# A change to a kernel

A Trainium2 kernel in raw Bass. Each change is traced through the code before it is run; then its result is given, and at the end why.

## The inputs

From the reference program:

~~~python
D_MODEL = 1024
BATCH = 1
SEQ = 256
DEPTH = 2
RMS_EPS = 1e-6
CHUNK = 128
A_HEADS = 4
A_HEAD_DIM = D_MODEL // 8
A_WIDTH = A_HEADS * A_HEAD_DIM
B_GROUP = 16
B_WIDTH = D_MODEL // 2
B_GROUPS = B_WIDTH // B_GROUP
B_STATE = 64
DT_MIN = 1e-3
DT_MAX = 1e-1
AB_IN = 2 * A_WIDTH + B_WIDTH
AB_OUT = A_WIDTH + B_WIDTH
C_HEADS = 8
QK_NOPE = 128
QK_ROPE = 64
V_HEAD = 128
Q_LORA = 384
KV_LORA = 256
C_IN = Q_LORA + KV_LORA + QK_ROPE
ROPE_THETA = 10000.0
Q_BLOCK = 128
D_FF = 2816
N_EXPERTS = 8
TOP_K = 2
D_FF_EXPERT = 3584
MOE_BLOCK = 128
kernel_name = "hybrid_sgu_s5_mla_moe_encoder"
~~~

The reference program's inputs, by name, type and shape:

~~~text
x: float32 [1, 256, 1024]
c: float32 [1, 1024]
ada_w: float32 [2, 1024, 6144]
ada_b: float32 [2, 6144]
norm_mix_g: float32 [2, 1024]
norm_ffn_g: float32 [2, 1024]
final_g: float32 [1024]
ab_w_in: float32 [1, 1024, 1536]
sgu_v_g: float32 [1, 4, 128]
sgu_w_s: float32 [1, 4, 128, 128]
sgu_b_s: float32 [1, 4, 128]
s5_lam_re: float32 [1, 2, 32, 64]
s5_lam_im: float32 [1, 2, 32, 64]
s5_log_dt: float32 [1, 2, 32]
s5_b_re: float32 [1, 2, 32, 64, 16]
s5_b_im: float32 [1, 2, 32, 64, 16]
s5_c_re: float32 [1, 2, 32, 16, 64]
s5_c_im: float32 [1, 2, 32, 16, 64]
s5_d: float32 [1, 512]
s5_w_glu: float32 [1, 512, 512]
ab_w_out: float32 [1, 1024, 1024]
ffn_w1: float32 [1, 1024, 2816]
ffn_w3: float32 [1, 1024, 2816]
ffn_w2: float32 [1, 2816, 1024]
mla_w_in: float32 [1, 1024, 704]
mla_q_norm_g: float32 [1, 384]
mla_kv_norm_g: float32 [1, 256]
mla_w_uq: float32 [1, 384, 1536]
mla_w_ukv: float32 [1, 256, 2048]
mla_w_o: float32 [1, 1024, 1024]
moe_w_router: float32 [1, 1024, 8]
moe_w1: float32 [1, 8, 1024, 3584]
moe_w3: float32 [1, 8, 1024, 3584]
moe_w2: float32 [1, 8, 3584, 1024]
~~~

## The kernel

This version passes the check below. Parts that the changes do not touch are left out, as marked.

~~~python
import concourse.bass as bass
from concourse import mybir
from contextlib import ExitStack
F32 = mybir.dt.float32
I32 = mybir.dt.int32
ALU = mybir.AluOpType
ACT = mybir.ActivationFunctionType
AX = mybir.AxisListType
P = 128
D, T = 1024, 256
KD, TT = D // P, T // P
EPS = 1e-6
HEADS_A = 4
STATE, GROUPS = 64, 32
QUADS = 4
S5_TILES = 32
BATCHES = S5_TILES // 2
F_DENSE = 2816 // P
HEADS, QT, KVT = 8, 3, 2
SCALE = (128 + 64) ** -0.5
E_N = 8
F_CHUNKS = 3584 // 512
SUB = 64
SUBS = T // SUB
SLOTS, ITEM = 7, 4096
TWO_PI = 6.283185307179586
ROUND = 12582912.0
OFF = 4096.0
SIZES = ([8 * 512] * 4 + [8 * 512] * 3 + [8 * 512] * 20 + [4 * 512] + [8 * 512] * 2
# ... lines 30 to 32 left out
I_MOE = 55
MOE_ITEMS = 3 * F_CHUNKS
COLS = {}
def _cols(table, spec):
    at = 0
    for name, n in spec:
        table[name] = (at, at + n)
        at += n
    return at
N_KEEP = _cols(COLS, [("c", 8), ("ada_b", 96), ("g_mix", 16), ("g_ffn", 16), ("g_fin", 8), ("g_sgu", 4),
                      ("d_skip", 4), ("g_q", 3), ("g_kv", 2), ("half_pi", 1), ("ident", P), ("step", 8), ("down", 8)])
COLS_A = {}
N_A = _cols(COLS_A, [("c_re", S5_TILES * 32), ("c_im", S5_TILES * 32),
                     ("lam_re", 32), ("lam_im", 32), ("log_dt", 32), ("w_s", 512), ("b_s", 512), ("iota", T)])
COLS_C = {}
N_C = _cols(COLS_C, [("cos", T), ("sin", T), ("rot", P)])
COLS_D = {}
N_D = _cols(COLS_D, [("router", 64), ("slot", SUBS * P), ("tri", P)])
def trunk(nc, x_in, keep_in, a_in, b_in, c_in, d_in, pre_in, moe_in, out, upto=4):
    ctx = ExitStack()
    with ctx:
        def sb(name, shape, dt=F32):
            return ctx.enter_context(nc.sbuf_tensor(name, shape, dt))
        def sem(name):
            return ctx.enter_context(nc.semaphore(name))
# ... lines 58 to 69 left out
        ARENA = 17008
        arena = sb("arena", [P, ARENA])
        psum = ctx.enter_context(nc.psum_tensor("psum", [P, 8, 512], F32))
        bank = [psum[:, i, :] for i in range(8)]
        def kp(name):
            a, b = COLS[name]
            return keep[:, a:b]
        ident = kp("ident")
        class Phase:
            def __init__(self):
                self.at = 0
            def cut(self, *shape):
                n = 1
                for s in shape:
                    n *= s
                v = arena[:, self.at:self.at + n]
                self.at += n
                assert self.at <= ARENA, self.at
                if len(shape) == 2:
                    v = v.rearrange("p (a b) -> p a b", a=shape[0])
                if len(shape) == 3:
                    v = v.rearrange("p (a b c) -> p a b c", a=shape[0], b=shape[1])
                return v
        ph = Phase()
        pa = ph.cut(N_A)
        def ka(name):
            a, b = COLS_A[name]
            return pa[:, a:b]
# ... lines 98 to 121 left out
        ph = Phase()
        silu_f = ph.cut(4, T)
        act_f = ph.cut(4, T)
        ph = Phase()
# ... lines 126 to 142 left out
        ph = Phase()
# ... lines 144 to 146 left out
        h_tok = ph.cut(TT, D)
        pick = ph.cut(SUBS, TT, SUB)
        g_pick = ph.cut(SUBS, TT, P)
        spread = ph.cut(SUBS, 2 * T)
        hg = ph.cut(SUBS, KD, SUB)
        silu_e = ph.cut(SUBS, 256)
        act_e = ph.cut(SUBS, 256)
        act_t = ph.cut(SUBS, 256)
        ye = ph.cut(SUBS, 512)
        y_moe = ph.cut(KD, T)
        rt = ph.cut(14, TT, E_N)
        logit, is1, key, one1, rest, one2, taken, off_taken, gate_a, gate_b = (rt[:, i] for i in range(10))
        cnt, over, upto_e = (rt[:, i, 0, :] for i in (10, 11, 12))
        pos = ph.cut(TT, E_N + 1)
        gate = ph.cut(TT, E_N + 1)
        top = ph.cut(4, TT)
        gates = ph.cut(5, TT)
        plan = ph.cut(SUBS, E_N + 1)
        plan_int = ctx.enter_context(nc.sbuf_tensor("plan_int", [1, SUBS, E_N + 1], I32))
        x_in_s, keep_s, pa_s, pc_s, pd_s = (sem(n) for n in ("x_loaded", "keep_loaded", "a_loaded", "c_loaded", "d_loaded"))
        item_in = [sem(f"item_in{i}") for i in range(SLOTS)]
        items_used = sem("items_used")
        act_own, dve_own, pool_own = sem("act_own"), sem("dve_own"), sem("pool_own")
        cs_ready, ones_ready = sem("cs_ready"), sem("ones_ready")
        sq_ready, ss_ready, var_ready, rstd_ready, xn_ready, h_act, h_dve = (
            sem(n) for n in ("sq_ready", "ss_ready", "var_ready", "rstd_ready", "xn_ready", "h_act", "h_dve"))
        row_ready, row_copied = sem("row_ready"), sem("row_copied")
        col_ready, col_used, mod_ready = sem("col_ready"), sem("col_used"), sem("mod_ready")
        b_loaded = [sem("b_loaded0"), sem("b_loaded1")]
        uvb_ready, uvb_act = sem("uvb_ready"), sem("uvb_act")
        rev_ready = sem("rev_ready")
        vvar_ready, vstd_ready, v_ready = sem("vvar_ready"), sem("vstd_ready"), sem("v_ready")
        s_ready, s_used = sem("s_ready"), sem("s_used")
        exps_ready, angle_ready, sc1_ready = sem("exps_ready"), sem("angle_ready"), sem("sc1_ready")
        turn_ready, tab_ready = sem("turn_ready"), sem("tab_ready")
        cmat_ready = sem("cmat_ready")
        vw_ready, vw_used, xs_ready, c_done, yq_ready, tab_used = (
            sem(n) for n in ("vw_ready", "vw_used", "xs_ready", "c_done", "yq_ready", "tab_used"))
        gelu_ready, glu_ready, sig_ready, ab_ready = (sem(n) for n in ("gelu_ready", "glu_ready", "sig_ready", "ab_ready"))
        proj_ready, x_updated = sem("proj_ready"), sem("x_updated")
        up_ready, silu_ready, actf_ready, down_done = (sem(n) for n in ("up_ready", "silu_ready", "actf_ready", "down_done"))
        z_ready, z_act, zsq_ready, zss_ready, zvar_ready, zstd_ready, lat_ready = (
            sem(n) for n in ("z_ready", "z_act", "zsq_ready", "zss_ready", "zvar_ready", "zstd_ready", "lat_ready"))
        rk_done, rq_done, qk_mm, qk_act, qk_dve, rope_ready = (
            sem(n) for n in ("rk_done", "rq_done", "qk_mm", "qk_act", "qk_dve", "rope_ready"))
        score_ready, max_ready, exp_ready, probs_ready, pt_mm, pt_ready, o_mm, o_ready = (
            sem(n) for n in ("score_ready", "max_ready", "exp_ready", "probs_ready", "pt_mm", "pt_ready", "o_mm", "o_ready"))
        logit_mm, taken_ready, pos_mm, gexp_ready, gdiff_ready, plan_ready, route_ready = (
            sem(n) for n in ("logit_mm", "taken_ready", "pos_mm", "gexp_ready", "gdiff_ready", "plan_ready", "route_ready"))
        tok_mm, tok_act, tok_dve = sem("tok_mm"), sem("tok_act"), sem("tok_dve")
        def sems(name):
            return [sem(f"{name}{i}") for i in range(SUBS)]
        pick_ready, hg_mm, hg_ready, g_ready, spread_mm, spread_ready = (
            sems(n) for n in ("pick_ready", "hg_mm", "hg_ready", "g_ready", "spread_mm", "spread_ready"))
        e_up, e_silu, e_act, e_turned, e_copied, e_down, ye_ready, back_mm, y_added = (
            sems(n) for n in ("e_up", "e_silu", "e_act", "e_turned", "e_copied", "e_down", "ye_ready", "back_mm", "y_added"))
        y_whole = sem("y_whole")
        stored = sem("stored")
        block = ctx.enter_context(nc.Block())
        ADA_OF = [(4 + b + b // 4, 2 if b % 4 == 3 else 1) for b in range(BATCHES)]
        SS_BANK = [2, 4, 0, 6, 0]
        N_NORM = {1: 1, 2: 2, 3: 3, 4: 4}[upto]
        def job_out(job):
            if job < 4:
                return qn[:, 2 * job:2 * job + 2, :]
            if job < 6:
                return qr[:, 2 * (job - 4):2 * (job - 4) + 2, :]
            if job < 10:
                return kn[:, 2 * (job - 6):2 * (job - 6) + 2, :]
            return vv[:, (job - 10) // 2, ((job - 10) % 2) * 512:((job - 10) % 2) * 512 + 512]
        def plan_of(eng, b):
            return (eng.value_load(plan_int[0:1, 0, bass.ds(b, 1)], min_val=1, max_val=SUBS),
                    [b] + [eng.value_load(plan_int[0:1, s, bass.ds(b, 1)], min_val=0, max_val=E_N) for s in range(1, SUBS)])
        def for_subs(eng, of, body):
            n_subs, n = of
            def rest_of(s):
                with eng.If(n_subs > s):
                    body(s, n[s])
                    if s + 1 < SUBS:
                        rest_of(s + 1)
            body(0, n[0])
            rest_of(1)
        def u_bank(c, s):
            return 2 if s == 1 else c % 2
        TURN_BANK, GATHER_BANK, SUM_BANK, BACK_BANK = 3, 1, 4, (3, 2, 3, 2)
        @block.sync
        def _(eng):
# ... lines 234 to 243 left out
            if upto == 4:
                def expert_items(e, b):
                    for m in range(MOE_ITEMS):
                        i = I_MOE + m
                        eng.wait_ge(items_used, b * MOE_ITEMS + (i - SLOTS + 1))
                        eng.dma_start(ring[:, i % SLOTS, :], moe_in[e, m]).then_inc(item_in[i % SLOTS], 16)
                expert_items(0, 0)
                with eng.Fori(1, E_N) as b:
                    expert_items(b, b)
            eng.wait_ge(h_dve, N_NORM + 1)
# ... lines 254 to 256 left out
        def _(eng):
            own = [0]
            def link(ins):
                own[0] += 1
                ins.then_inc(pool_own, 1)
                eng.wait_ge(pool_own, own[0])
# ... lines 263 to 265 left out
            for b in range(BATCHES):
# ... lines 267 to 275 left out
                link(ins)
                link(eng.tensor_scalar(whole, part, ROUND, ROUND, ALU.add, ALU.subtract))
                if b >= 2:
                    eng.wait_ge(tab_ready, b - 1)
                eng.tensor_tensor(turn[:, b % 2], part, whole, ALU.subtract).then_inc(turn_ready, 1)
                eng.wait_ge(turn_ready, b + 1)
            if upto >= 3:
# ... lines 283 to 288 left out
        def _(eng):
            own = [0]
            def link(ins):
                own[0] += 1
                ins.then_inc(act_own, 1)
                eng.wait_ge(act_own, own[0])
            def copy_row(a):
                eng.wait_ge(row_ready, a + 1)
                if a >= 2:
                    eng.wait_ge(col_ready, a - 1)
                eng.activation(row[:, a % 2, :], bank[a % 2][:, 0:P], ACT.Copy).then_inc(row_copied, 1)
            def norm(n, final=False):
                if n == 0:
                    eng.wait_ge(x_in_s, 16)
                else:
                    eng.wait_ge(x_updated, KD * n)
                eng.activation(sq[:, :, :], x[:, :, :], ACT.Square).then_inc(sq_ready, 1)
                if n == 0:
                    return
                norm_root(n)
                norm_apply(n, final)
            def norm_root(n):
                eng.wait_ge(var_ready, n + 1)
                eng.activation(rstd[:, :], var[:, :], ACT.Sqrt).then_inc(rstd_ready, 1)
            def norm_apply(n, final=False):
                if final:
                    return
                eng.wait_ge(xn_ready, n + 1)
                eng.wait_ge(mod_ready, 1 + (n > 0))
                sh = (n // 2) * 48 + (n % 2) * 24
                for k in range(0, KD, 2):
                    ins = eng.activation(h[:, k, :], sq[:, k, :], ACT.Identity, bias=mod[:, sh + k:sh + k + 1],
                                         scale=gain[:, n, k:k + 1])
                ins.then_inc(h_act, 1)
            eng.wait_ge(keep_s, 16)
            link(eng.activation(cs[:, :], kp("c"), ACT.Silu))
            eng.activation(cs_rows[:, :, :], cs[:, :].unsqueeze(2).to_broadcast([P, KD, 32]), ACT.Copy).then_inc(cs_ready, 1)
            norm(0)
# ... lines 327 to 336 left out
            link(eng.activation(tmp_b, th, ACT.Abs))
            eng.activation(c1, tmp_b, ACT.Sin, bias=kp("half_pi"), scale=-TWO_PI).then_inc(exps_ready, 1)
            def tables(b):
                eng.wait_ge(turn_ready, b + 1)
                if b >= 2:
                    eng.wait_ge(tab_used, b - 1)
                link(eng.activation(tab_s[:, b % 2], turn[:, b % 2], ACT.Sin, scale=TWO_PI))
                link(eng.activation(turn[:, b % 2], turn[:, b % 2], ACT.Abs))
                eng.activation(tab_c[:, b % 2], turn[:, b % 2], ACT.Sin, bias=kp("half_pi"), scale=-TWO_PI)\
                    .then_inc(tab_ready, 1)
# ... lines 347 to 411 left out
            if upto == 4:
# ... lines 413 to 418 left out
                def gathered(s, n):
                    eng.wait_ge(hg_mm[s], n + 1)
                    eng.activation(hg[:, s], bank[GATHER_BANK].rearrange("p (a b) -> p a b", a=KD), ACT.Copy)\
                        .then_inc(hg_ready[s], 1)
                for_subs(eng, plan_of(eng, 0), gathered)
                with eng.Fori(0, E_N) as b:
                    now, then = plan_of(eng, b), plan_of(eng, b + 1)
                    def silu(s, n, c):
                        eng.wait_ge(e_up[s], n * F_CHUNKS + c + 1)
                        eng.activation(silu_e[:, s, :], bank[u_bank(c, s)][:, 0:256], ACT.Silu).then_inc(e_silu[s], 1)
                    def spread_out(s, n):
                        eng.wait_ge(spread_mm[s], n + 1)
                        eng.activation(spread[0:64, s, 0:T], bank[SUM_BANK + s][0:64, 0:T], ACT.Copy)
                        eng.activation(spread[64:128, s, T:2 * T], bank[SUM_BANK + s][64:128, 0:T], ACT.Copy)\
                            .then_inc(spread_ready[s], 1)
                    def turned(s, n, c):
                        eng.wait_ge(e_turned[s], n * F_CHUNKS + c + 1)
                        eng.activation(act_t[:, s, :], bank[TURN_BANK][:, 0:256], ACT.Copy).then_inc(e_copied[s], 1)
                    for_subs(eng, now, lambda s, n: silu(s, n, 0))
                    for_subs(eng, now, spread_out)
                    for c in range(F_CHUNKS - 1):
                        def both(s, n):
                            turned(s, n, c)
                            silu(s, n, c + 1)
# ... lines 443 to 447 left out
        def _(eng):
            own = [0]
            def link(ins):
                own[0] += 1
                ins.then_inc(dve_own, 1)
                eng.wait_ge(dve_own, own[0])
            def norm(n, final=False):
                eng.wait_ge(ss_ready, n + 1)
                link(eng.tensor_scalar(var[:, :], bank[SS_BANK[n]][:, 0:T], 1.0 / D, EPS, ALU.mult, ALU.add))
                eng.reciprocal(var[:, :], var[:, :]).then_inc(var_ready, 1)
                if n == 0:
                    return
                norm_apply(n, final)
# ... lines 461 to 474 left out
            def make_gain(n):
                sc = (n // 2) * 48 + (n % 2) * 24 + 8
                g = kp("g_mix" if n % 2 == 0 else "g_ffn")[:, (n // 2) * 8:(n // 2) * 8 + 8]
                return eng.scalar_tensor_tensor(gain[:, n, :], mod[:, sc:sc + 8], 1.0, g, ALU.add, ALU.mult)
            def residual(count, gate_at, base_bank, ready, done):
                for m in range(KD):
                    eng.wait_ge(ready, done(m))
                    eng.scalar_tensor_tensor(x[:, m, :], bank[base_bank + m // 2][:, (m % 2) * T:(m % 2) * T + T],
                                             mod[:, gate_at + m:gate_at + m + 1], x[:, m, :], ALU.mult, ALU.add)\
                        .then_inc(x_updated, 1)
            def take_columns(a):
                eng.wait_ge(col_ready, a + 1)
                eng.tensor_tensor(mod[:, 4 * a:4 * a + 4], bank[a % 2][:, P:2 * P:32], kp("ada_b")[:, 4 * a:4 * a + 4],
                                  ALU.add).then_inc(col_used, 1)
                eng.wait_ge(col_used, a + 1)
# ... lines 490 to 502 left out
            link(eng.tensor_scalar(whole_th, th, ROUND, ROUND, ALU.add, ALU.subtract))
            eng.tensor_tensor(th, th, whole_th, ALU.subtract).then_inc(angle_ready, 1)
            def output_matrices():
                eng.wait_ge(exps_ready, 2)
# ... lines 507 to 530 left out
                link(eng.tensor_tensor(c_im, c_im, frb, ALU.mult))
                eng.scalar_tensor_tensor(c_im, c_im, -1.0, w2, ALU.mult, ALU.subtract).then_inc(cmat_ready, 1)
                eng.wait_ge(cmat_ready, 1)
            def norm_v():
                eng.wait_ge(uvb_act, 6)
                vsq = sq[:, 0:4, :].rearrange("p a (b c) -> p (a b) c", c=P)
                v8 = va.rearrange("p a (b c) -> p (a b) c", c=P)
                link(eng.tensor_tensor(vsq, v8, v8, ALU.mult))
                link(eng.tensor_reduce(vstat, vsq, AX.X, ALU.add))
                link(eng.tensor_scalar(vstat, vstat, 1.0 / P, EPS, ALU.mult, ALU.add))
                eng.reciprocal(vstat, vstat).then_inc(vvar_ready, 1)
                eng.wait_ge(vstd_ready, 1)
                eng.tensor_tensor(v8, v8, vstat.unsqueeze(2).to_broadcast([P, 8, P]), ALU.mult).then_inc(v_ready, 1)
# ... lines 544 to 548 left out
            def gating():
                for g in range(HEADS_A):
                    eng.wait_ge(s_ready, g // 2 + 1)
                    src = bank[6 + g // 2][:, (g % 2) * T:(g % 2) * T + T].rearrange("p (a b) -> p a b", a=TT)
                    dst = s_tmp[:, g % 2, :].rearrange("p (a b) -> p a b", a=TT)
                    link(eng.scalar_tensor_tensor(dst, src, kp("g_sgu")[:, g:g + 1],
                                                  b_s[:, g, :].unsqueeze(1).to_broadcast([P, TT, P]), ALU.mult, ALU.add))
                    ins = eng.tensor_tensor(ab[:, g, :], ua[:, g, :], s_tmp[:, g % 2, :], ALU.mult)
                    link(ins)
                eng.sem_inc(s_used, 1)
            def combine(q):
                eng.wait_ge(c_done, 4 * (q + 1))
                yb = bank[6 + q % 2]
                link(eng.scalar_tensor_tensor(ab[:, 4 + q, :], ub[:, q, :], kp("d_skip")[:, q:q + 1], yb[:, 0:T],
                                              ALU.mult, ALU.add))
                eng.tensor_tensor(ab[:, 4 + q, :], ab[:, 4 + q, :], yb[:, T:2 * T][:, ::-1], ALU.add).then_inc(yq_ready, 1)
                eng.wait_ge(yq_ready, q + 1)
            for b in range(BATCHES):
# ... lines 567 to 579 left out
                eng.tensor_tensor(zr, zr, t1, ALU.add)
                link(eng.tensor_tensor(zi, zi, t2, ALU.subtract))
                for i, t in enumerate(tiles):
                    m = mag[:, t:t + 1].to_broadcast([P, T])
# ... lines 584 to 589 left out
                link(eng.tensor_tensor(t2, zi, s, ALU.mult))
                link(eng.tensor_tensor(xre[:, b % 2], t1, t2, ALU.subtract))
                eng.tensor_tensor(t1, zr, s, ALU.mult)
                eng.tensor_tensor(t2, zi, c, ALU.mult).then_inc(tab_used, 1)
# ... lines 594 to 610 left out
            link(make_gain(3))
            eng.sem_inc(mod_ready, 1)
            eng.wait_ge(glu_ready, 2)
            for i in range(2):
# ... lines 615 to 628 left out
            if upto >= 3:
# ... lines 630 to 639 left out
                for k in range(QT + KVT):
                    g = kp("g_q")[:, k:k + 1] if k < QT else kp("g_kv")[:, k - QT:k - QT + 1]
                    ins = eng.scalar_tensor_tensor(z[:, k, :], z[:, k, :], g, rstd2[:, int(k >= QT), :], ALU.mult, ALU.mult)
                ins.then_inc(lat_ready, 1)
# ... lines 644 to 648 left out
                for i in range(2):
# ... lines 650 to 653 left out
                    link(eng.tensor_tensor(qr[:, 2 * i:2 * i + 2, :], rope_tmp[:, 0:2, :], rope_tmp[:, 2:4, :], ALU.add))
                eng.sem_inc(rope_ready, 1)
                for hd in range(HEADS + 2):
                    if hd < HEADS:
# ... lines 658 to 672 left out
                        eng.tensor_copy(att[:, g, :], bank[4 + g % 2][:, 0:T]).then_inc(o_ready, 1)
                residual(3, 64, 0, proj_ready, lambda m: KD + m + 1)
                norm(3, upto == 3)
            if upto == 4:
                eng.wait_ge(pd_s, 16)
                for i in range(1, 4, 2):
                    eng.wait_ge(tok_mm, i + 1)
                    eng.tensor_copy(h_tok[:, i // 2, (i % 2) * 512:(i % 2) * 512 + 512], bank[i][:, :]).then_inc(tok_dve, 1)
                eng.memset(spread, 0.0)
                eng.memset(y_moe, 0.0).then_inc(y_whole, 1)
                eng.wait_ge(logit_mm, 1)
                b3 = [P, TT, E_N]
                down = kp("down").unsqueeze(1).to_broadcast(b3)
                def wide(v):
                    return v.unsqueeze(2).to_broadcast(b3)
                link(eng.tensor_copy(logit, bank[4][:, 0:16].rearrange("p (a b) -> p a b", a=TT)))
                def best(src, m, first):
                    link(eng.tensor_reduce(top[:, m, :], src, AX.X, ALU.max))
                    link(eng.tensor_tensor(is1, src, wide(top[:, m, :]), ALU.is_equal))
                    link(eng.tensor_tensor(key, is1, down, ALU.mult))
                    link(eng.tensor_reduce(top[:, m + 1, :], key, AX.X, ALU.max))
                    link(eng.tensor_tensor(first, key, wide(top[:, m + 1, :]), ALU.is_equal))
                best(logit, 0, one1)
                link(eng.scalar_tensor_tensor(rest, one1, -3.0e38, logit, ALU.mult, ALU.add))
                best(rest, 2, one2)
                eng.tensor_tensor(taken, one1, one2, ALU.add).then_inc(taken_ready, 1)
                eng.tensor_tensor(gates[:, 0, :], top[:, 2, :], top[:, 0, :], ALU.subtract).then_inc(gdiff_ready, 1)
                eng.wait_ge(taken_ready, 1)
                eng.tensor_scalar(off_taken, taken, -OFF, OFF, ALU.mult, ALU.add)
                eng.memset(pos[:, :, E_N:E_N + 1], OFF)
                eng.memset(gate[:, :, E_N:E_N + 1], 0.0)
                eng.memset(plan, 1.0)
                eng.wait_ge(pos_mm, 1)
                link(eng.tensor_copy(cnt, bank[5][:, 16:24]))
                link(eng.tensor_tensor(pos[:, :, 0:E_N], bank[5][:, 0:16].rearrange("p (a b) -> p a b", a=TT), off_taken, ALU.add))
                for sub in range(1, SUBS):
                    link(eng.tensor_scalar(over, cnt, float(SUB * sub), None, ALU.is_gt))
                    link(eng.tensor_tensor(plan[:, 0, 0:E_N], plan[:, 0, 0:E_N], over, ALU.add))
                    link(eng.tensor_tensor_scan(upto_e, kp("step"), over, 0.0, ALU.mult, ALU.add))
                    link(eng.tensor_tensor(plan[:, sub, 0:E_N], upto_e, over, ALU.subtract))
                eng.tensor_copy(plan_int[0:1, :, :], plan[0:1, :, :]).then_inc(plan_ready, 1)
                eng.wait_ge(plan_ready, 1)
                def pick_of(e):
                    def body(s, n):
                        for i in range(TT):
                            ins = eng.tensor_scalar(pick[:, s, i, :], slot_no[:, s * P:s * P + SUB],
                                                    pos[:, i, bass.ds(e, 1)], None, ALU.is_equal)
                        ins.then_inc(pick_ready[s], 1)
                    return body
                for_subs(eng, plan_of(eng, 0), pick_of(0))
# ... lines 723 to 727 left out
                link(eng.tensor_tensor(gate_b, one2, wide(gates[:, 4, :]), ALU.mult))
                link(eng.tensor_tensor(gate[:, :, 0:E_N], gate_a, gate_b, ALU.add))
                with eng.Fori(0, E_N) as b:
                    now, then = plan_of(eng, b), plan_of(eng, b + 1)
                    def gated_pick(s, n):
                        for i in range(TT):
                            ins = eng.tensor_scalar(g_pick[:, s, i, :], slot_no[:, s * P:(s + 1) * P], pos[:, i, bass.ds(b, 1)],
                                                    gate[:, i, bass.ds(b, 1)], ALU.is_equal, ALU.mult)
                        ins.then_inc(g_ready[s], 1)
                    def product(s, n, c):
                        eng.wait_ge(e_silu[s], n * F_CHUNKS + c + 1)
                        eng.tensor_tensor(act_e[:, s, :], silu_e[:, s, :], bank[u_bank(c, s)][:, 256:512], ALU.mult)\
                            .then_inc(e_act[s], 1)
                    for_subs(eng, now, gated_pick)
                    for c in range(F_CHUNKS):
                        for_subs(eng, now, lambda s, n: product(s, n, c))
                    for_subs(eng, then, pick_of(b + 1))
                    def sum_out(s, n):
                        eng.wait_ge(e_down[s], n + 1)
                        eng.tensor_copy(ye[:, s, :], bank[SUM_BANK + s]).then_inc(ye_ready[s], 1)
                    def add_back(s, n):
                        for i in range(4):
                            eng.wait_ge(back_mm[s], n * 4 + i + 1)
                            two = y_moe.rearrange("p (a b) c -> p b a c", a=2)[:, i]
                            eng.tensor_tensor(two, two, bank[BACK_BANK[i]].rearrange("p (a b) -> p a b", a=2), ALU.add)\
                                .then_inc(y_added[s], 1)
                        eng.wait_ge(y_added[s], n * 4 + 4)
                    for_subs(eng, now, sum_out)
                    for_subs(eng, now, add_back)
                    eng.sem_inc(y_whole, 1)
                for m in range(KD):
                    eng.scalar_tensor_tensor(x[:, m, :], y_moe[:, m, :], mod[:, 88 + m:89 + m], x[:, m, :],
                                             ALU.mult, ALU.add).then_inc(x_updated, 1)
                norm(4, True)
        @block.tensor
        def _(eng):
            def item(i, k):
                eng.wait_ge(item_in[i % SLOTS], 16 * (i // SLOTS + 1))
                n = SIZES[i]
                return ring[:, i % SLOTS, 0:n].rearrange("p (k n) -> p k n", k=k)
            def norm_sum(n):
                eng.wait_ge(sq_ready, n + 1)
                for k in range(KD):
                    ins = eng.matmul(bank[SS_BANK[n]][:, 0:T], ones[:, :], sq[:, k, :], start=k == 0, stop=k == KD - 1)
                ins.then_inc(ss_ready, 1)
            def ada(a):
                i = a if a < 4 else I_ADA2 + a - 4
                w = item(i, KD)
                if a >= 2:
                    eng.wait_ge(col_used, a - 1)
                for k in range(KD):
                    for j in range(4):
                        ins = eng.matmul(bank[a % 2][32 * j:32 * j + 32, 0:P], cs_rows[:, k, :], w[:, k, j * P:(j + 1) * P],
                                         start=k == 0, stop=k == KD - 1, tile_position=(0, 32 * j))
                ins.then_inc(row_ready, 1)
                eng.wait_ge(row_ready, a + 1)
                eng.sem_inc(items_used, 1)
            def ada_turn(a):
                eng.wait_ge(row_copied, a + 1)
                eng.transpose(bank[a % 2][:, P:2 * P], row[:, a % 2, :], ident).then_inc(col_ready, 1)
            def h_ready(n):
                eng.wait_ge(h_act, n + 1)
                eng.wait_ge(h_dve, n + 1)
# ... lines 791 to 799 left out
            def tiles4(i, base, ready):
                w = item(i, KD)
                for m in range(4):
                    for k in range(KD):
                        ins = eng.matmul(bank[base + m // 2][:, (m % 2) * T:(m % 2) * T + T], w[:, k, m * P:(m + 1) * P],
                                         h[:, k, :], start=k == 0, stop=k == KD - 1)
                    if m == 3:
                        ins.then_inc(items_used, 1)
                        eng.wait_ge(items_used, i + 1)
                        eng.sem_inc(ready, 1)
                    elif m == 1:
                        ins.then_inc(ready, 1)
            def b_products(b):
                q, dr, jp = b // 4, (b // 2) % 2, b % 2
                if b == 0:
                    eng.wait_ge(uvb_act, 2)
                elif b >= 2:
                    eng.wait_ge(vw_used, b - 1)
                n = b // 2
# ... lines 819 to 828 left out
            def c_products(b):
                q, dr, jp = b // 4, (b // 2) % 2, b % 2
                eng.wait_ge(xs_ready, b + 1)
                if q >= 2 and b % 4 == 0:
                    eng.wait_ge(yq_ready, q - 1)
                for mat, xs in ((c_re, xre), (c_im, xim)):
                    for i in range(2):
                        r, t = 32 * (2 * jp + i), dr * 16 + q * 4 + 2 * jp + i
                        ins = eng.matmul(bank[6 + q % 2][r:r + 32, dr * T:(dr + 1) * T], mat[:, t, :], xs[:, b % 2, i, :],
                                         start=xs is xre, stop=xs is xim, tile_position=(0, r))
                ins.then_inc(c_done, 1)
# ... lines 840 to 849 left out
            eng.wait_ge(uvb_ready, 6)
            eng.sem_inc(items_used, 1)
            for b in range(BATCHES):
                for i in range(ADA_OF[b][1]):
# ... lines 854 to 882 left out
            def project(first, src, base, count):
                for i in range(2):
                    w = item(first + i, KD)
                    for m in range(4):
                        t = 4 * i + m
                        for k in range(KD):
                            ins = eng.matmul(bank[base + t // 2][:, (t % 2) * T:(t % 2) * T + T], w[:, k, m * P:(m + 1) * P],
                                             src[:, k, :], start=k == 0, stop=k == KD - 1)
                        if t % 2:
                            ins.then_inc(proj_ready, 2)
                    eng.wait_ge(proj_ready, count + 4 * i + 4)
                    eng.sem_inc(items_used, 1)
# ... lines 895 to 900 left out
                def up(f):
                    c, r = f // 4, f % 4
                    n = min(4, F_DENSE - 4 * c)
                    i = I_FFN + 3 * c
                    w1, w3 = item(i, KD), item(i + 1, KD)
                    if f >= 4:
                        eng.wait_ge(actf_ready, f - 3)
                    for o, w in ((0, w1), (T, w3)):
                        for k in range(KD):
                            ins = eng.matmul(bank[f % 4][:, o:o + T], w[:, k, r * P:(r + 1) * P], h[:, k, :],
                                             start=k == 0, stop=k == KD - 1)
                    ins.then_inc(up_ready, 1)
                    if r == n - 1:
                        eng.wait_ge(up_ready, f + 1)
                        eng.sem_inc(items_used, 2)
                def down(f):
                    c, r = f // 4, f % 4
                    n = min(4, F_DENSE - 4 * c)
                    w2 = item(I_FFN + 3 * c + 2, n)
                    eng.wait_ge(actf_ready, f + 1)
                    for m in range(KD):
                        ins = eng.matmul(bank[4 + m // 2][:, (m % 2) * T:(m % 2) * T + T], w2[:, r, m * P:(m + 1) * P],
                                         act_f[:, f % 4, :], start=f == 0 and m % 2 == 0, stop=f == F_DENSE - 1,
                                         skip_group_check=True)
                    ins.then_inc(down_done, 1)
                    if r == n - 1:
                        eng.wait_ge(down_done, f + 1)
                        eng.sem_inc(items_used, 1)
# ... lines 929 to 935 left out
            if upto >= 3:
# ... lines 937 to 945 left out
                eng.wait_ge(z_ready, 3)
                eng.sem_inc(items_used, 2)
                eng.wait_ge(zsq_ready, 1)
                for k in range(QT):
# ... lines 950 to 956 left out
                def job_begin(job):
                    if job >= 4:
                        if job % 2 == 0:
                            eng.wait_ge(qk_act, job // 2 - 1)
                        else:
                            eng.wait_ge(qk_dve, job // 2 - 1)
                def two_tiles(job, w, kt, src0, col):
                    job_begin(job)
                    for i in range(2):
                        for k in range(kt):
                            ins = eng.matmul(bank[job % 4][:, i * T:(i + 1) * T], w[:, k, col + i * P:col + (i + 1) * P],
                                             z[:, src0 + k, :], start=k == 0, stop=k == kt - 1)
                    ins.then_inc(qk_mm, 1)
# ... lines 970 to 975 left out
                eng.wait_ge(qk_mm, 6)
                eng.sem_inc(items_used, 2)
                w = item(I_MLA + 4, 4)
                for job in range(6, 10):
# ... lines 980 to 987 left out
                eng.wait_ge(qk_mm, 14)
                eng.sem_inc(items_used, 1)
                for i in range(4):
                    ins = eng.matmul(bank[4 + i // 2][:, (i % 2) * T:(i % 2) * T + T], rot, qr[:, i, :], start=True, stop=True)
# ... lines 992 to 995 left out
                def scores(hd):
                    if hd >= 2:
                        eng.wait_ge(exp_ready, hd - 1)
                    r = 64 * (hd % 2)
                    for i in range(TT):
                        o = bank[hd % 2][:, i * T:(i + 1) * T]
                        eng.matmul(o, qn[:, hd, i * P:(i + 1) * P], kn[:, hd, :], start=True, stop=False)
                        ins = eng.matmul(o, qr[r:r + 64, hd // 2, i * P:(i + 1) * P], k_rope[r:r + 64, :], start=False, stop=True)
                    ins.then_inc(score_ready, 1)
                def turn_probs(hd):
                    eng.wait_ge(probs_ready, hd + 1)
                    if hd >= 2:
                        eng.wait_ge(pt_ready, hd - 1)
                    for kt in range(TT):
                        for i in range(TT):
                            ins = eng.transpose(bank[2 + hd % 2][:, kt * T + i * P:kt * T + (i + 1) * P],
                                                probs[:, hd % 2, i, kt * P:(kt + 1) * P], ident)
                    ins.then_inc(pt_mm, 1)
                def values(hd):
                    eng.wait_ge(pt_ready, hd + 1)
                    if hd >= 2:
                        eng.wait_ge(o_ready, hd - 1)
                    for kt in range(TT):
                        ins = eng.matmul(bank[4 + hd % 2][:, 0:T], vv[:, kt, hd * P:(hd + 1) * P], probs_t[:, hd % 2, kt, :],
                                         start=kt == 0, stop=kt == TT - 1)
                    ins.then_inc(o_mm, 1)
# ... lines 1022 to 1032 left out
            if upto == 4:
# ... lines 1034 to 1054 left out
                def gather(s, n, of):
                    eng.wait_ge(pick_ready[s], n + 1)
                    if s:
                        eng.wait_ge(hg_ready[s - 1], of[1][s - 1] + 1)
                    for k in range(KD):
                        for i in range(TT):
                            ins = eng.matmul(bank[GATHER_BANK][:, k * SUB:(k + 1) * SUB], h_tok[:, i, k * P:(k + 1) * P],
                                             pick[:, s, i, :], start=i == 0, stop=i == TT - 1)
                    ins.then_inc(hg_mm[s], 1)
                first = plan_of(eng, 0)
                for_subs(eng, first, lambda s, n: gather(s, n, first))
                with eng.Fori(0, E_N) as b:
                    now, then = plan_of(eng, b), plan_of(eng, b + 1)
                    def e_item(m, k):
                        i = I_MOE + m
                        eng.wait_ge(item_in[i % SLOTS], b * (16 * MOE_ITEMS // SLOTS) + 16 * (i // SLOTS + 1))
                        return ring[:, i % SLOTS, :].rearrange("p (k n) -> p k n", k=k)
                    def turn(s, n, c):
                        eng.wait_ge(e_act[s], n * F_CHUNKS + c + 1)
                        if s:
                            eng.wait_ge(e_copied[s - 1], now[1][s - 1] * F_CHUNKS + c + 1)
                        for q in range(2):
                            ins = eng.transpose(bank[TURN_BANK][:, q * P:(q + 1) * P], act_e[:, s, q * P:(q + 1) * P], ident)
                        ins.then_inc(e_turned[s], 1)
                    def up(s, n, c, used):
                        if c == 0:
                            eng.wait_ge(hg_ready[s], n + 1)
                        if s >= 2:
                            before = 0 if s == 2 else 2
                            eng.wait_ge(e_act[before], now[1][before] * F_CHUNKS + c + 1)
                        if s == 1:
                            if c:
                                eng.wait_ge(e_act[s], n * F_CHUNKS + c)
                            else:
                                eng.wait_ge(y_whole, b + 1)
                        for o, m in ((0, UP_ITEM[c]), (256, UP_ITEM[c] + 1)):
                            w = e_item(m, KD)
                            for k in range(KD):
                                for j in range(2):
                                    ins = eng.matmul(bank[u_bank(c, s)][64 * j:64 * j + 64, o:o + 256], hg[:, s, k, :],
                                                     w[:, k, 256 * j:256 * j + 256], start=k == 0, stop=k == KD - 1,
                                                     tile_position=(0, 64 * j))
                                    if s == 0 and used and o == 0 and k == 0 and j == 0:
                                        ins.then_inc(items_used, used)
                            if o == 0 and c:
                                turn(s, n, c - 1)
                        ins.then_inc(e_up[s], 1)
                    def down(s, n, c, used):
                        w = e_item(DOWN_ITEM[c], 4)
                        eng.wait_ge(e_copied[s], n * F_CHUNKS + c + 1)
                        if c == 0:
                            eng.wait_ge(spread_ready[s], n + 1)
                        for t in range(4):
                            for j in range(2):
                                ins = eng.matmul(bank[SUM_BANK + s][64 * j:64 * j + 64, :],
                                                 act_t[:, s, (t % 2) * P + (t // 2) * 64:(t % 2) * P + (t // 2) * 64 + 64],
                                                 w[:, t, 512 * j:512 * j + 512], start=c == 0 and t == 0,
                                                 stop=c == F_CHUNKS - 1 and t == 3, tile_position=(0, 64 * j))
                                if s == 0 and t == 0 and j == 0:
                                    ins.then_inc(items_used, used)
                        if c == F_CHUNKS - 1:
                            ins.then_inc(e_down[s], 1)
                    def spread_turn(s, n):
                        eng.wait_ge(g_ready[s], n + 1)
                        for i in range(TT):
                            ins = eng.transpose(bank[SUM_BANK + s][:, i * P:(i + 1) * P], g_pick[:, s, i, :], ident)
                        ins.then_inc(spread_mm[s], 1)
                    def back(s, n):
                        eng.wait_ge(ye_ready[s], n + 1)
                        for i in range(4):
                            if i >= 2:
                                eng.wait_ge(y_added[s], n * 4 + i - 1)
                            elif s:
                                eng.wait_ge(y_added[s - 1], now[1][s - 1] * 4 + i + 3)
                            for j in range(2):
                                ins = eng.matmul(bank[BACK_BANK[i]][:, j * T:(j + 1) * T], ye[:, s, i * P:(i + 1) * P],
                                                 spread[:, s, j * T:(j + 1) * T], start=True, stop=True)
                                if s == 0 and i == 0 and j == 0:
                                    ins.then_inc(items_used, 1)
                            ins.then_inc(back_mm[s], 1)
                    for_subs(eng, now, lambda s, n: up(s, n, 0, 0))
                    for_subs(eng, now, spread_turn)
                    eng.wait_ge(y_whole, b + 1)
                    for c in range(F_CHUNKS - 1):
                        for_subs(eng, now, lambda s, n: up(s, n, c + 1, 2 if c == 0 else 1))
                        for_subs(eng, now, lambda s, n: down(s, n, c, 2))
                    for_subs(eng, now, lambda s, n: turn(s, n, F_CHUNKS - 1))
                    for_subs(eng, then, lambda s, n: gather(s, n, then))
                    for_subs(eng, now, lambda s, n: down(s, n, F_CHUNKS - 1, 1))
                    for_subs(eng, now, back)
                norm_sum(4)
UP_ITEM, DOWN_ITEM, MOE_ORDER = [], [], []
# ... lines 1147 to 1153 left out
def layout(inp):
# ... lines 1155 to 1157 left out
    def col(v):
        return np.asarray(v, f).reshape(-1, P).T
    def tiles(w, n):
        k = w.shape[0] // P
        return w.reshape(k, P, w.shape[1]).transpose(1, 0, 2).reshape(P, -1)
# ... lines 1163 to 1165 left out
    def put(dst, table, name, v):
        s, e = table[name]
        dst[:, s:e] = v
# ... lines 1169 to 1178 left out
    put(keep, COLS, "ident", np.eye(P, dtype=f))
    put(keep, COLS, "step", 1.0)
    put(keep, COLS, "down", np.arange(E_N, 0, -1, dtype=f)[None, :])
    out["keep"] = keep
    pa = np.zeros((P, N_A), f)
# ... lines 1184 to 1206 left out
    put(pc, COLS_C, "cos", np.tile(np.cos(ang), (4, 1)))
    put(pc, COLS_C, "sin", np.tile(np.concatenate([-np.sin(ang), np.sin(ang)]), (2, 1)))
# ... lines 1209 to 1214 left out
    put(pd, COLS_D, "router", tiles(a["moe_w_router"][0], 8))
    put(pd, COLS_D, "slot", (np.arange(SUBS)[:, None] * SUB + np.arange(P)[None, :] % SUB).reshape(1, -1))
    put(pd, COLS_D, "tri", np.triu(np.ones((P, P), f), 1))
    out["pd"] = pd
    pre = np.zeros((I_MOE, P, ITEM), f)
    def item(i, w):
        pre[i, :, 0:w.shape[1]] = w
# ... lines 1222 to 1232 left out
        cut = slice(j * 512, min((j + 1) * 512, F_DENSE * P))
# ... lines 1234 to 1245 left out
    out["pre"] = pre
    moe = np.zeros((E_N, MOE_ITEMS, P, ITEM), f)
    for n, (which, c) in enumerate(MOE_ORDER):
        w = a["moe_" + which][0]
        if which == "w2":
            moe[:, n] = w[:, c * 512:(c + 1) * 512].reshape(E_N, 4, P, D).transpose(0, 2, 1, 3).reshape(E_N, P, ITEM)
        else:
            moe[:, n] = w[:, :, c * 512:(c + 1) * 512].reshape(E_N, KD, P, 512).transpose(0, 2, 1, 3).reshape(E_N, P, ITEM)
    out["moe"] = moe
    return out
def program(nc, shapes, upto=4):
    args = [nc.dram_tensor(f"in_{n}", s, F32, kind="ExternalInput").ap() for n, s in shapes.items()]
    out = nc.dram_tensor("out_0", (P, KD, T), F32, kind="ExternalOutput").ap()
    trunk(nc, *args, out, upto=upto)
def kernel(**inputs):
    import numpy as np
    import concourse.bacc as bacc
    from concourse.bass_utils import run_bass_kernel_spmd
    arrays = layout(inputs)
    nc = bacc.Bacc("TRN2", target_bir_lowering=False, num_devices=1)
    program(nc, {n: arrays[n].shape for n in ("x", "keep", "pa", "pb", "pc", "pd", "pre", "moe")})
    r = run_bass_kernel_spmd(nc, [{f"in_{n}": v for n, v in arrays.items()}], core_ids=[0])
    y = np.asarray(r.results[0]["out_0"])
    return np.ascontiguousarray(y.transpose(1, 0, 2).reshape(D, T).T).reshape(1, T, D)
~~~

## The check

Each version is built for the chip and then run in the instruction-level simulator with its race detector on. The run must end, and the outputs must be finite and agree with the reference within bounds. A version can fail by a data race, a semaphore race, a deadlock, NaN or inf, wrong values, a read of memory that it has not written, or a refusal by the build. The simulator fills memory that was never written with NaN and refuses most reads of bytes that still belong to an earlier tile. The race detector takes semaphore waits and drains, with what follows from them, as order. Queue order serves between TensorE's matmuls and transposes, except in the row-tile case below; on another engine it does not order a compute instruction's write after an earlier compute instruction's read, whatever the distance. It also counts as data races, when nothing orders them, two engines on one PSUM bank and 32-partition quadrant, reads included; two matmuls from different row tiles of one tiling mode into one bank and quadrant; and two Pool instructions in which different Q7 cores both read or both write the same 16 partitions, the cores being counted from each operand's start partition. A wait on an engine's compute instruction covers its earlier compute instructions. Most reads of SBUF or PSUM bytes last written under another tensor's name are refused, padding included.

## Change 1, to the kernel above

~~~diff
--- before.py
+++ after.py
@@ -161,8 +161,8 @@
         gate = ph.cut(TT, E_N + 1)
         top = ph.cut(4, TT)
         gates = ph.cut(5, TT)
-        plan = ph.cut(SUBS, E_N + 1)
-        plan_int = ctx.enter_context(nc.sbuf_tensor("plan_int", [1, SUBS, E_N + 1], I32))
+        plan = ph.cut(SUBS + 1, E_N + 1)
+        plan_int = ctx.enter_context(nc.sbuf_tensor("plan_int", [1, SUBS + 1, E_N + 1], I32))
         x_in_s, keep_s, pa_s, pc_s, pd_s = (sem(n) for n in ("x_loaded", "keep_loaded", "a_loaded", "c_loaded", "d_loaded"))
         item_in = [sem(f"item_in{i}") for i in range(SLOTS)]
         items_used = sem("items_used")
@@ -198,9 +198,9 @@
             return [sem(f"{name}{i}") for i in range(SUBS)]
         pick_ready, hg_mm, hg_ready, g_ready, spread_mm, spread_ready = (
             sems(n) for n in ("pick_ready", "hg_mm", "hg_ready", "g_ready", "spread_mm", "spread_ready"))
-        e_up, e_silu, e_act, e_turned, e_copied, e_down, ye_ready, back_mm, y_added = (
-            sems(n) for n in ("e_up", "e_silu", "e_act", "e_turned", "e_copied", "e_down", "ye_ready", "back_mm", "y_added"))
-        y_whole = sem("y_whole")
+        e_up, e_silu, e_act, e_turned, e_copied, e_down, ye_ready, back_mm = (
+            sems(n) for n in ("e_up", "e_silu", "e_act", "e_turned", "e_copied", "e_down", "ye_ready", "back_mm"))
+        y_added = sem("y_added")
         stored = sem("stored")
         block = ctx.enter_context(nc.Block())
         ADA_OF = [(4 + b + b // 4, 2 if b % 4 == 3 else 1) for b in range(BATCHES)]
@@ -679,7 +679,7 @@
                     eng.wait_ge(tok_mm, i + 1)
                     eng.tensor_copy(h_tok[:, i // 2, (i % 2) * 512:(i % 2) * 512 + 512], bank[i][:, :]).then_inc(tok_dve, 1)
                 eng.memset(spread, 0.0)
-                eng.memset(y_moe, 0.0).then_inc(y_whole, 1)
+                eng.memset(y_moe, 0.0).then_inc(y_added, 1)
                 eng.wait_ge(logit_mm, 1)
                 b3 = [P, TT, E_N]
                 down = kp("down").unsqueeze(1).to_broadcast(b3)
@@ -710,6 +710,8 @@
                     link(eng.tensor_tensor(plan[:, 0, 0:E_N], plan[:, 0, 0:E_N], over, ALU.add))
                     link(eng.tensor_tensor_scan(upto_e, kp("step"), over, 0.0, ALU.mult, ALU.add))
                     link(eng.tensor_tensor(plan[:, sub, 0:E_N], upto_e, over, ALU.subtract))
+                link(eng.tensor_tensor_scan(upto_e, kp("step"), plan[:, 0, 0:E_N], 0.0, ALU.mult, ALU.add))
+                link(eng.tensor_tensor(plan[:, SUBS, 0:E_N], upto_e, plan[:, 0, 0:E_N], ALU.subtract))
                 eng.tensor_copy(plan_int[0:1, :, :], plan[0:1, :, :]).then_inc(plan_ready, 1)
                 eng.wait_ge(plan_ready, 1)
                 def pick_of(e):
@@ -746,15 +748,15 @@
                         eng.wait_ge(e_down[s], n + 1)
                         eng.tensor_copy(ye[:, s, :], bank[SUM_BANK + s]).then_inc(ye_ready[s], 1)
                     def add_back(s, n):
+                        eng.wait_ge(y_added, (earlier + s) * 4 + 1)
                         for i in range(4):
                             eng.wait_ge(back_mm[s], n * 4 + i + 1)
                             two = y_moe.rearrange("p (a b) c -> p b a c", a=2)[:, i]
                             eng.tensor_tensor(two, two, bank[BACK_BANK[i]].rearrange("p (a b) -> p a b", a=2), ALU.add)\
-                                .then_inc(y_added[s], 1)
-                        eng.wait_ge(y_added[s], n * 4 + 4)
+                                .then_inc(y_added, 1)
                     for_subs(eng, now, sum_out)
+                    earlier = eng.value_load(plan_int[0:1, SUBS, bass.ds(b, 1)], min_val=0, max_val=E_N * SUBS)
                     for_subs(eng, now, add_back)
-                    eng.sem_inc(y_whole, 1)
                 for m in range(KD):
                     eng.scalar_tensor_tensor(x[:, m, :], y_moe[:, m, :], mod[:, 88 + m:89 + m], x[:, m, :],
                                              ALU.mult, ALU.add).then_inc(x_updated, 1)
@@ -1065,6 +1067,7 @@
                 for_subs(eng, first, lambda s, n: gather(s, n, first))
                 with eng.Fori(0, E_N) as b:
                     now, then = plan_of(eng, b), plan_of(eng, b + 1)
+                    earlier = eng.value_load(plan_int[0:1, SUBS, bass.ds(b, 1)], min_val=0, max_val=E_N * SUBS)
                     def e_item(m, k):
                         i = I_MOE + m
                         eng.wait_ge(item_in[i % SLOTS], b * (16 * MOE_ITEMS // SLOTS) + 16 * (i // SLOTS + 1))
@@ -1086,7 +1089,7 @@
                             if c:
                                 eng.wait_ge(e_act[s], n * F_CHUNKS + c)
                             else:
-                                eng.wait_ge(y_whole, b + 1)
+                                eng.wait_ge(y_added, earlier * 4 + 1)
                         for o, m in ((0, UP_ITEM[c]), (256, UP_ITEM[c] + 1)):
                             w = e_item(m, KD)
                             for k in range(KD):
@@ -1122,10 +1125,8 @@
                     def back(s, n):
                         eng.wait_ge(ye_ready[s], n + 1)
                         for i in range(4):
-                            if i >= 2:
-                                eng.wait_ge(y_added[s], n * 4 + i - 1)
-                            elif s:
-                                eng.wait_ge(y_added[s - 1], now[1][s - 1] * 4 + i + 3)
+                            if s or i >= 2:
+                                eng.wait_ge(y_added, (earlier + s) * 4 + i)
                             for j in range(2):
                                 ins = eng.matmul(bank[BACK_BANK[i]][:, j * T:(j + 1) * T], ye[:, s, i * P:(i + 1) * P],
                                                  spread[:, s, j * T:(j + 1) * T], start=True, stop=True)
@@ -1134,7 +1135,7 @@
                             ins.then_inc(back_mm[s], 1)
                     for_subs(eng, now, lambda s, n: up(s, n, 0, 0))
                     for_subs(eng, now, spread_turn)
-                    eng.wait_ge(y_whole, b + 1)
+                    eng.wait_ge(y_added, earlier * 4 + 1)
                     for c in range(F_CHUNKS - 1):
                         for_subs(eng, now, lambda s, n: up(s, n, c + 1, 2 if c == 0 else 1))
                         for_subs(eng, now, lambda s, n: down(s, n, c, 2))
~~~

### Trace

1. The hunks, in order.
- `plan` and `plan_int` grow from `SUBS` to `SUBS + 1` rows of nine.
- The list `y_added` (one per sub) and `y_whole` become one semaphore `y_added`.
- The `y_moe` memset increments `y_added` by 1.
- Two linked Vector instructions fill `plan[:, SUBS, 0:E_N]` from `upto_e` and `plan[:, 0]`.
- `add_back` gains a wait at its start and loses the one at its end; its adds increment the shared semaphore; `earlier` is loaded before it; `eng.sem_inc(y_whole, 1)` goes.
- TensorE loads `earlier`; `up` for s = 1 waits on `earlier * 4 + 1`.
- `back` waits on `(earlier + s) * 4 + i`.
- The wait after `spread_turn` becomes `earlier * 4 + 1`.

2. Space. Printed cuts are 2048 + 512 + 1024 + 2048 + 2048 + 1024 * 3 + 2048 + 2048 + 224 + 18 + 18 + 8 + 10 = 15130. `plan` is then 45, giving 15175. What lines 144 to 146 cut is left out; the router constants, `N_D` = 64 + 512 + 128 = 704, would bring 15879 of 17008. The growth is 9 words in the arena and 36 bytes for `plan_int`, so no fault shows here.

3. Are the new plan values right? After the loop over `sub`, `plan[:, 0, e]` is 1 plus the number of thresholds exceeded, which is the number of subs executed. With counts giving [2, 1, 3, ...], the scan with multiplier 1 gives [2, 3, 6, ...], and subtracting gives [0, 2, 3, ...]: exactly the subs executed by earlier experts. The scan overwrites `upto_e` after its last reader, which `link` waited for. The scan is linked before the subtract reads it, and the subtract is linked before `tensor_copy(plan_int...)`. Column `E_N` of the new row keeps 1.0 from `eng.memset(plan, 1.0)`, so nothing unwritten is copied. Values are small integers, exact in fp32.

4. Bounds and availability. `earlier` is loaded for b = 0 to 7 within nine columns, from 0 to at most 28, within `max_val` 32. On Vector, `eng.wait_ge(plan_ready, 1)` precedes it. On TensorE the loop already loads `plan_int` through `plan_of`; the wait that opens those reads lies in the omitted lines 1034 to 1054. The closure `add_back` uses `earlier` only when called, after the assignment.

5. Semaphore arithmetic. The memset brings `y_added` to 1. Add i of sub s of an expert with prefix E brings it to 1 + 4(E + s) + i + 1. Every increment is on a Vector instruction, and that queue is strict FIFO by the PSUM page of the Trainium skill, so a count names one set of increments. With E = 3, s = 1: start 17, after add 0 18, after add 3 21. The wait at the start of `add_back`, (3 + 1) * 4 + 1 = 17, is all four adds of the previous sub. No semaphore race is seen.

6. `back` and the PSUM banks 3, 2, 3, 2, for E = 3, s = 1. i = 0 waits 16: adds 0 to 2 of sub 0, so bank 3 is read out. i = 1 waits 17: add 3, bank 2 free. i = 2 waits 18: add 0 of this sub. i = 3 waits 19: add 1. Each reuse follows the last Vector read of the bank. For s = 0 and i < 2 there is no wait on adds; the wait `earlier * 4 + 1` after `spread_turn` covers the earlier expert, as `y_whole` did.

7. `up` for s = 1, c = 0 writes bank 2, last read by add 3 of the previous expert's last sub. `earlier * 4 + 1` is that add's count; for b = 0 it is 1, the memset. The `turn` calls on bank 3 come after the same wait on TensorE. That removal of `y_whole` is made good.

8. Deadlock: could the wait at the start of `add_back` outrun its producers? It names only the memset and earlier Vector adds, already issued. `back` names adds whose `back_mm` was issued before. For i = 3 the count is add 1, which needs `back_mm` of i = 1 only. No cycle.

9. Now the removed end wait, `eng.wait_ge(y_added[s], n * 4 + 4)`. Which reads of `y_moe` depended on it? Two: the next `add_back`, which has its own start wait, and the loop after the experts:
`eng.scalar_tensor_tensor(x[:, m, :], y_moe[:, m, :], mod[...], x[:, m, :], ...)`.
Between the last add and this line the new code has no wait at all: `sem_inc(y_whole, 1)` is gone as well, and nothing follows `for_subs(eng, now, add_back)`.

10. Which adds are ordered there by other means? The view `"p (a b) c -> p b a c"` with a = 2 makes add i write rows i and i + 4. On the last sub, Vector's wait for `back_mm` of i = 3 follows TensorE's wait for (E + s) * 4 + 3, that is adds 0 and 1 complete. So rows 0, 4, 1, 5 are ordered. Adds 2 and 3 have no waiter: the largest count waited for in this sub is 4(E + s) + 3, while add 2 brings 4(E + s) + 4 and add 3 brings 4(E + s) + 5.

11. Trip by trip: m = 0 reads row 0, ordered; m = 1 reads row 1, ordered; m = 2 reads row 2, written by add 2 with only add 3 and two updates between; m = 3 reads row 3, written by add 3; m = 6 and m = 7 likewise. Does queue order save this? The Vector page says that the drain between instructions does not make a same-engine read after a write safe without a semaphore. It also says that one intervening instruction removed the stale read in the measurement, so values may come out right. The check, however, takes semaphore waits and drains as order and gives queue order only to TensorE.

12. Could the loop's end or the `If` branches serve as a drain? The printed code issues no drain there, and the kernel puts a wait of its own wherever one Vector instruction reads another's result. The Trainium skill does not describe a drain at this builder's `Fori` end; its sequencer description has control instructions handled while engine instructions are queued. `norm(4, True)` waits on `ss_ready`, but only after the updates, too late.

13. Remaining place: `ye` and `g_pick` in the next expert. `ye` is rewritten after the Vector waits on `back_mm`, which cover TensorE's reads, and `g_pick` after `e_down`. Neither used the removed wait.

14. Weighing. Counting, banks and plan rows hold. The one fault is the unordered pair on `y_moe` rows 2, 3, 6 and 7: the last sub's adds 2 and 3 against the final updates of `x`. It is present whatever the routing. The forecast is a reported data race; the residual doubt is whether the loop end drains or the detector accepts the distance between Vector instructions.

Verdict before the run: it fails with a data race (chance of passing: 10 in 100).

### Result

The version failed with a data race.

~~~text
RaceCondition: Single-core race (core 0)
READ(arena) without proper synchronization with prior op WRITE(arena) which is DVE instruction #706, but this READ is only synchronized with DVE instructions through #705.
Prior Instruction I-3133 : DVE TensorTensor wait:S[back_mm2]>=R[DVE_tmp_3130] out=[dt.float32@arena_set+14016:[[17008, 128], [1024, 2], [1, 256]]] in=[dt.float32@arena_set+14016:[[17008, 128], [1024, 2], [1, 256]], dt.float32@psum_set+1536:[[4096, 128], [1, 512]]] op=AluOpType.add  update:S[y_added]++1
Current Instruction I-3175 : DVE TensorScalarPtr out=[dt.float32@x_set+512:[[2048, 128], [1, 256]]] in=[dt.float32@arena_set+14016:[[17008, 128], [1, 256]], dt.float32@mod_set+90:[[96, 128], [1, 1]], dt.float32@x_set+512:[[2048, 128], [1, 256]]] op0=AluOpType.mult reverse0=False op1=AluOpType.add reverse1=False apply_transpose=False is_tensor_scalar_addr=False is_scalar_tensor_tensor=True is_tensor_tensor_scan=False negate_second_output=False  update:S[x_updated]++1
~~~

## Trying a fix

Steps 9 to 11 found this fault. Prior I-3133, DVE #706, is add 2: it waits on `back_mm2` and writes y_moe row 2 at arena+14016. Current I-3175 is the m = 2 update, x+512 and mod+90, ordered only through #705, add 1. An end wait must supply the order.

~~~diff
--- before.py
+++ after.py
@@ -755,4 +755,5 @@
                             eng.tensor_tensor(two, two, bank[BACK_BANK[i]].rearrange("p (a b) -> p a b", a=2), ALU.add)\
                                 .then_inc(y_added, 1)
+                        eng.wait_ge(y_added, (earlier + s) * 4 + 5)
                     for_subs(eng, now, sum_out)
                     earlier = eng.value_load(plan_int[0:1, SUBS, bass.ds(b, 1)], min_val=0, max_val=E_N * SUBS)
~~~

Add 3 of a sub brings `y_added` to (earlier + s) * 4 + 5, so the wait covers all four adds before the final updates, whatever the routing. It names adds already issued, and their `back` matmuls need no later count, so no deadlock arises. The single semaphore and prefix row stay, and no space is used. What remains is one more register expression per sub, or a second fault hidden behind the first. Chance of passing: 90 in 100.

The patched version passed the check.

The run confirms that a wait for `(earlier + s) * 4 + 5` after each sub's adds orders the final updates; the patched version was not run on a chip. It cures the fault. The end wait "must supply the order" is too strong: one wait for the final count after the expert loop also would. Vector now waits after every sub, as in the passing kernel, and this makes the start wait redundant.

## Why change 1 failed

The check's rule decides it: between Vector instructions a semaphore wait or a drain gives order, and queue order does not. In the passing kernel `eng.wait_ge(y_added[s], n * 4 + 4)`, run after every sub, protected these reads.

A chip's fate is unsettled. The Vector page of the Trainium skill calls a same-engine read after a write unsafe without a semaphore, but one intervening Vector instruction cleared its measured case; here add 3 and two updates intervene, so stale data is unlikely (not run).

The trace in hindsight. Steps 9 to 11 decided it, and they hold.

Step 2 is false in its totals: "15130" should be 15126, so "15175" is 15171 and "15879" is 15875, still under 17008. Its 704 words for left-out lines were a guess; the message supports it, since 12800 + 704 + 512 = 14016.

Step 4 left TensorE's wait before loading `plan_int` to unprinted lines. The doubt of steps 12 and 14 is settled as far as the check goes: for the detector neither the loop's end nor the distance gave order. The trace named no second fault, and the patched version showed none.

To carry over. When a wait moves from the end of a loop body to its start, check the reader after the last trip: even on the same Vector queue, it must be ordered after the last trip's writes, by a semaphore wait that covers them or by an explicit drain.
